# A change to a kernel

A Trainium2 kernel in raw Bass. Each change is traced through the code before it is run; then its result is given, and at the end why.

## The inputs

From the reference program:

~~~python
D_MODEL = 1024
BATCH = 1
SEQ = 256
DEPTH = 2
GRID_W = 64
CTX_LEN = 256
NA_HEAD_DIM = 64
NA_HEADS = (D_MODEL // 2) // NA_HEAD_DIM
NA_WIDTH = NA_HEADS * NA_HEAD_DIM
NA_KH = 8
NA_KW = 16
ML_HEAD_DIM = 128
ML_HEADS = (D_MODEL // 2) // ML_HEAD_DIM
ML_WIDTH = ML_HEADS * ML_HEAD_DIM
ML_CHUNK = 128
ML_GATE_CAP = 15.0
AB_IN_WIDTH = 3 * NA_WIDTH + 4 * ML_WIDTH + 4 * ML_HEADS
RW_HEAD_DIM = 64
RW_HEADS = D_MODEL // RW_HEAD_DIM
RW_DECAY_LORA = 64
RW_AAA_LORA = 64
RW_GATE_LORA = 160
RW_GN_EPS = 64e-5
D_FF = 4 * D_MODEL
ROPE_BASE = 10000.0
NORM_EPS = 1e-6
N_EVEN = (DEPTH + 1) // 2
N_ODD = DEPTH // 2
BLOCK = 128
D_FF_2 = 2816
EPS = 1e-6
SB_HEADS = 8
SB_HEAD_DIM = 64
SB_WIDTH = SB_HEADS * SB_HEAD_DIM
SG_GROUPS = 8
SG_GROUP_DIM = 64
SG_WIDTH = SG_GROUPS * SG_GROUP_DIM
SG_CHUNK = 128
EVEN_IN = 3 * SB_WIDTH + 2 * SG_WIDTH
EVEN_MIX = SB_WIDTH + SG_WIDTH
MLA_HEADS = 16
MLA_NOPE = 64
MLA_ROPE = 32
MLA_QK = MLA_NOPE + MLA_ROPE
MLA_V = 64
MLA_Q_LORA = 512
def setup_inputs(seed=0):
    out = dict(first_inputs(seed))
    for name, value in second_inputs(seed + 1).items():
        if name != "x":
            out[name + "_2"] = value
    return out
def setup_inputs(seed=0):
    import zlib
    import numpy as np
    out = dict(_drawn_inputs(seed))
    spreads = {}
    factors = {'na_q_norm': 8.0,
     'na_k_norm': 8.0,
     'na_rpb': 8.0,
     'ml_head_norm': 8.0,
     'rw_w1': 8.0,
     'rw_w2': 8.0,
     'rw_a0': 7.715,
     'rw_lnx_w': 6.427,
     'rw_lnx_b': 8.0,
     'ffn_pre_norm_2': 5.851,
     'mix_norm_2': 4.069,
     'sgu_ln_gain_2': 8.0,
     'sgu_ln_bias_2': 8.0,
     'mla_q_lora_gain_2': 8.0,
     'mla_kv_lora_gain_2': 8.0,
     'mla_q_gain_2': 8.0,
     'mla_k_gain_2': 8.0,
     'xmem_norm_2': 8.0,
     'xmem_mem_norm_2': 8.0,
     'xmem_q_gain_2': 8.0,
     'xmem_k_gain_2': 8.0,
     'ffn_post_norm_2': 7.003}
    for name, (base, spread) in spreads.items():
        noise = np.random.default_rng([zlib.crc32(name.encode()), seed]).standard_normal(out[name].shape)
        drawn = base * np.exp(spread * noise) if base else spread * noise
        out[name] = jnp.asarray(drawn.astype(out[name].dtype))
    for name, factor in factors.items():
        out[name] = (out[name] * factor).astype(out[name].dtype)
    return out
~~~

## The kernel

This version passes the check below. Parts that the changes do not touch are left out, as marked.

~~~python
from contextlib import ExitStack
from itertools import chain
import numpy as np
import concourse.bass as bass
from concourse import mybir
ALU = mybir.AluOpType
ACT = mybir.ActivationFunctionType
F32 = mybir.dt.float32
F32R = mybir.dt.float32r
I32 = mybir.dt.int32
AX = mybir.AxisListType
P = 128
# ... lines 13 to 83 left out
    def wait_ge(self, sem, value):
        if self.passed.get(sem.name, 0) < value:
            self.eng.wait_ge(sem, value)
            self.passed[sem.name] = value
def bidir_dual_stack(nc, a, out, scratch_mod, scratch_rpb, noted):
    const_at, n_const = constant_columns()
    with ExitStack() as ctx:
        def sb(name, shape, dt=F32):
            return ctx.enter_context(nc.sbuf_tensor(name, shape, dt))
        sems, count, now, stages, own, tiles = {}, {}, {}, {}, {}, {}
        def sem(name):
            if name not in sems:
                sems[name] = ctx.enter_context(nc.semaphore(name))
            return sems[name]
        def stage(side, name):
            stages[side.name] = name
# ... lines 100 to 104 left out
        def up(side, event=None):
            name = f"{stages[side.name]}_by_{side.name}"
            own[side.name] = (add(name, 1, event), count[name])
            return own[side.name][0], 1
# ... lines 109 to 112 left out
        def when(event):
            if noted is None:
                return sem("uncounted"), 1
            name, value = noted[event]
            return sem(name), value
# ... lines 118 to 183 left out
        def plan_ada(layer, n0, ns):
            for n in range(n0, n0 + ns):
                plan((f"ada{layer}", n, 0), a["ada_w"][layer], KT, 512 * n, 512)
# ... lines 187 to 250 left out
        def raw_view(name):
            return ring[:, slab_at[name] % RING, :].rearrange("p (k n) -> p k n", k=8)
        def low_view(name):
# ... lines 254 to 256 left out
        def high_act(act, name, halves=(0, 1)):
# ... lines 258 to 262 left out
            for h in halves:
                k = slice(4 * h, min(4 * h + 4, rows))
                nc.scalar.copy(high_view(name)[:, k, :], raw_view(name)[:, k, :]).then_inc(*up(act, ("high", name, h)))
        def low_dve(dve, name, h):
            stage(dve, "split")
            k = slice(4 * h, min(4 * h + 4, slab_rows(name)))
            dve.wait_ge(*when(("high", name, h)))
            nc.vector.tensor_tensor(low_view(name)[:, k, :], raw_view(name)[:, k, :],
                                    high_view(name).bitcast(F32)[:, k, :], ALU.subtract)\
                .then_inc(*up(dve, ("low", name, h)))
# ... lines 273 to 279 left out
        def parts(name):
            high, low = high_view(name), low_view(name)
            return ((high, 0), (high, 1), (low, 0))
        def rows3_pe(pe, name, lhs, kt, n_total, banks, tiles=(0, 1), first=0, key=None, hidden=None):
            stage(pe, "rows")
            for n in range(first, n_total // 512):
                for k0 in range(0, kt, 8):
                    w = (name, n, k0 // 8)
                    nk = min(8, kt - k0)
                    for t in range(2):
# ... lines 290 to 292 left out
                        for k in range(nk):
# ... lines 294 to 297 left out
                            if k % 4 == 0:
                                pe.wait_ge(*when(("low", w, k // 4)))
# ... lines 300 to 424 left out
        def norm_out_act(act, key):
# ... lines 426 to 430 left out
            for k in range(KT):
# ... lines 432 to 441 left out
                if dest is not None:
                    ins.then_inc(*up(act, (key, "high", k)))
# ... lines 444 to 447 left out
        def norm_out_dve(dve, key):
# ... lines 449 to 451 left out
            for k in range(KT):
# ... lines 453 to 463 left out
                elif shift is None:
                    dve.wait_ge(*when((key, "high", 2 * b + 1)))
                    ins = nc.vector.scalar_tensor_tensor(dest[1][:, k, :], src_, scale[:, k:k + 1],
                                                         dest[0].bitcast(F32)[:, k, :], ALU.mult, ALU.subtract)
                else:
                    dve.wait_ge(*when((key, "high", 2 * b + 1)))
# ... lines 470 to 473 left out
                    ins = nc.vector.tensor_tensor(dest[1][:, k, :], full, dest[0].bitcast(F32)[:, k, :], ALU.subtract)
# ... lines 475 to 515 left out
        def first_mod_dve(dve):
# ... lines 517 to 529 left out
            def low_x(k):
                dve.wait_ge(*when(("first high", k)))
                nc.vector.tensor_tensor(hT_parts[:, k, :], hT[:, k, :], ab_high_x.bitcast(F32)[:, k, :], ALU.subtract)\
                    .then_inc(*up(dve, ("first", "low", k)))
# ... lines 534 to 538 left out
        def first_high_act(act):
            stage(act, "norm")
            for k in range(KT):
                act.wait_ge(*when(("first", k)))
                nc.scalar.copy(ab_high_x[:, k, :], hT[:, k, :]).then_inc(*up(act, ("first high", k)))
# ... lines 544 to 620 left out
        def bias_pool(pool):
            stage(pool, "bias")
            pool.wait_ge(*when(("dma", "rpb")))
            pool.wait_ge(*when(("ada", "full", 0)))
            nc.gpsimd.dma_start(scratch_rpb, pad.unsqueeze(1).to_broadcast([56, 64, 127]))\
                .then_inc(landing("rpb rows"), 16)
            pool.wait_ge(*when(("dma", "rpb rows")))
            for r in range(4):
                qt, r2 = divmod(r, 2)
                nc.gpsimd.dma_start(nab[64 * r2:64 * r2 + 64, qt, :, :, :].rearrange("p a b c -> p (a b) c"), bass.AP(tensor=scratch_rpb.tensor, offset=(3 - r) * 8 * 64 * 127 + 63,
                                  ap=[[126, 64], [64 * 127, 32], [1, 64]]))\
                    .then_inc(landing("bias"), 16)
            pool.wait_ge(*when(("dma", "bias")))
            pool.wait_ge(*when(("dma", "const rest")))
            nc.gpsimd.tensor_tensor(
                nab.rearrange("p a b c d -> p (a b c) d"),
                nab.rearrange("p a b c d -> p (a b c) d"),
                cst("window_add").unsqueeze(1).to_broadcast([P, 64, 64]), ALU.add).then_inc(*up(pool, "bias ready"))
            pool.wait_ge(*latest(pool))
        def ada_bias_pool(pool, part):
            layer, n0, ns, base = ADA_PARTS[part]
            for v in range(2):
                nc.gpsimd.dma_start(adab[base + v:base + 4 * ns:4, :],
                                    a["ada_b"][layer, 512 * n0:512 * (n0 + ns)].rearrange("(i f) -> i f", f=512))\
                    .then_inc(landing(f"ada_b {part}"), 16)
        def late_bias_pool(pool):
            stage(pool, "bias")
            layer, n0, ns, base = ADA_PARTS[2]
            pool.wait_ge(*when(("mod", "turned", 0)))
            nc.gpsimd.memset(adab[base:base + 4 * ns, :], 0.0).then_inc(*up(pool))
            pool.wait_ge(*latest(pool))
            ada_bias_pool(pool, 2)
        def setup_pe(pe):
            pe.wait_ge(*when(("dma", "const")))
            for i, (rows, ev) in enumerate(((ROWS_A, "vec_a"), (ROWS_B, "vec_b"))):
                pe.wait_ge(*when(("dma", ev)))
                pe.wait_ge(*bank(i, ("vec", i)))
                n = rows["rows"]
                nc.tensor.transpose(psum[:, i, 0:n], sc[0:n, i, 0:P], ident[0:n, 0:n]).then_inc(*up(pe, ("vec", "turned", i)))
        def setup_dve(dve):
            for i, (col, rows) in enumerate(((colA, ROWS_A), (colB, ROWS_B))):
                dve.wait_ge(*when(("vec", "turned", i)))
                n = rows["rows"]
                nc.vector.tensor_copy(col[:, 0:n], psum[:, i, 0:n]).then_inc(*up(dve, ("read", ("vec", i))))
                dve.wait_ge(*latest(dve))
        def setup_act(act):
            act.wait_ge(*when(("read", ("vec", 1))))
            act.wait_ge(*when("csil zero"))
            for i, name in enumerate(("c", "c_ctx")):
                nc.scalar.activation(silu[:, :, i], colB[:, ROWS_B[name]:ROWS_B[name] + 8], ACT.Silu).then_inc(*up(act))
                act.wait_ge(*latest(act))
            nc.scalar.copy(csil_parts[:, :, 28:30], silu).then_inc(*up(act, "silu high"))
        def silu_low_dve(dve):
            stage(dve, "setup")
            dve.wait_ge(*when("silu high"))
            nc.vector.tensor_tensor(csil_parts[:, :, 30:32], silu, csil[:, :, 28:30], ALU.subtract)\
                .then_inc(*up(dve, "silu c"))
        ADA_PARTS = ((0, 0, 4, 0), (0, 4, 8, 32), (1, 0, 4, 0), (1, 4, 8, 64))
        ADA_BANK = (2, 6, 7, 0)
        ADA_FIRST = (None, 0, 32, 48)
        def ada_slab(g):
            return ("ada0", 4 + g // 4, 0) if g < 32 else ("ada1", g // 4 - 8, 0)
        def ada_quarter(view, g):
            return view(ada_slab(g))[:, 2 * (g % 4):2 * (g % 4) + 2, :]
        def ada_high_at(g):
            return area(1024 * (g % 4) if g < 48 else (16400, 20496)[g % 2], 2, 512, rounded=True)
        def ada_high_act(act, g):
            held = stages[act.name]
            stage(act, "ada_split")
            act.wait_ge(*when(("slab", slab_at[ada_slab(g)])))
            if g < 4:
                act.wait_ge(*when(("qk", "turned", 7)))
            elif g < 48:
                act.wait_ge(*when(("ada quarter", g - 4)))
            elif g < 50:
                act.wait_ge(*when("gate columns full"))
            else:
                act.wait_ge(*when(("ada quarter", g - 2)))
            nc.scalar.copy(ada_high_at(g), ada_quarter(raw_view, g)).then_inc(*up(act, ("ada high", g)))
            stage(act, held)
        def ada_low_dve(dve, g):
            held = stages[dve.name]
            stage(dve, "ada_split")
            dve.wait_ge(*when(("ada high", g)))
# ... lines 705 to 717 stand in the diff
            return 3 * (u + 1) // 2 - 3 * u // 2
        def ada_matmuls(pe, part):
            layer, n0, ns, base = ADA_PARTS[part]
            rows = psum[0:4 * ns, ADA_BANK[part], :]
            stage(pe, "ada")
            pe.wait_ge(*bank(ADA_BANK[part], ("ada", part)))
            pe.wait_ge(*when("silu c"))
            pe.wait_ge(*when(("dma", f"ada_b {part}")))
            pe.wait_ge(*when(("dma", "const")))
            at = slice(base, base + 4 * ns)
            nc.tensor.matmul(rows, ident[at, at], adab[at, :], start=True, stop=False)
            for i in range(ns):
                name = (f"ada{layer}", n0 + i, 0)
                live = slice(28 - 4 * i, 28 - 4 * i + 4 * ns)
                for q in range(4):
                    stage(pe, "ada")
                    last = i == ns - 1 and q == 3
                    if part == 0:
                        s = slab(pe, name)
                        for k in (2 * q, 2 * q + 1):
                            ins = nc.tensor.matmul(rows, csil[:, k, live], s[:, k, :], start=False, stop=last and k == 7)
                    else:
                        g = ADA_FIRST[part] + 4 * i + q
                        pe.wait_ge(*when(("ada low", g)))
                        high, low = ada_high_at(g), ada_quarter(low_view, g)
                        for j in range(2):
                            for w in (high, low):
                                ins = nc.tensor.matmul(rows, csil_parts[:, 2 * q + j, live], w[:, j, :], start=False,
                                                       stop=last and j == 1 and w is low)
                    if part or q == 3:
                        ins.then_inc(*up(pe, ("ada", "full", part) if last else None))
                        here = (f"ada_by_{pe.name}", count[f"ada_by_{pe.name}"])
                        if part:
                            now[("ada quarter", g)] = here
                        if q == 3:
                            now[("used", slab_at[name])] = here
                    yield
        def fill(pe, queue, n):
            held = stages[pe.name]
            for _ in range(n):
                next(queue, None)
            stage(pe, held)
        def ada_rows_act(act, part):
            stage(act, "ada")
            layer, n0, ns, base = ADA_PARTS[part]
            act.wait_ge(*when(("ada", "full", part)))
            nc.scalar.copy(adab[base:base + 4 * ns, :], psum[0:4 * ns, ADA_BANK[part], :])\
                .then_inc(*up(act, ("read", ("ada", part))))
            also(("ada", "rows", part), ("read", ("ada", part)))
        def ada_turn_pe(pe, part, b):
            stage(pe, "ada")
            layer, n0, ns, base = ADA_PARTS[part]
            at = slice(base, base + 4 * ns)
            pe.wait_ge(*when(("ada", "rows", part)))
            pe.wait_ge(*bank(b, ("mod", part)))
            for j in range(4):
                ins = nc.tensor.matmul(psum[:, b, 2 * ns * j:2 * ns * j + 2 * ns], adab[at, P * j:P * j + P],
                                       cst("pairsum")[at, 0:2 * ns], start=True, stop=True)
            ins.then_inc(*up(pe, ("mod", "turned", part)))
        def ada_sum_pe(pe, part, b):
            stage(pe, "ada")
            layer, n0, ns, base = ADA_PARTS[part]
            at = slice(base, base + 4 * ns)
            pe.wait_ge(*bank(b, ("sum", part)))
            nc.tensor.matmul(psum[0:2 * ns, b, :], cst("pairsum")[at, 0:2 * ns], adab[at, :], start=True, stop=True)\
                .then_inc(*up(pe, ("sum", "full", part)))
        def ada_sum_act(act, part, b):
            stage(act, "ada")
            layer, n0, ns, base = ADA_PARTS[part]
            act.wait_ge(*when(("sum", "full", part)))
            nc.scalar.copy(adab[base:base + 2 * ns, :], psum[0:2 * ns, b, :]).then_inc(*up(act, ("read", ("sum", part))))
            also(("ada", "sums", part), ("read", ("sum", part)))
        def ada_turn_dve(dve, part, b):
            stage(dve, "ada")
            layer, n0, ns, base = ADA_PARTS[part]
            dve.wait_ge(*when(("mod", "turned", part)))
            src = psum[:, b, 0:8 * ns].rearrange("p (j i v) -> p v i j", j=4, v=2)
            for v in range(2):
                at = 48 * v + 4 * n0
                ins = nc.vector.tensor_copy(modcol[:, layer, at:at + 4 * ns].rearrange("p (i j) -> p i j", j=4), src[:, v])
                ins.then_inc(*up(dve, ("read", ("mod", part)) if v else None))
            dve.wait_ge(*latest(dve))
        def ada_store_pool(pool, part):
            stage(pool, "ada")
            layer, n0, ns, base = ADA_PARTS[part]
            pool.wait_ge(*when(("ada", "sums", part)))
# ... lines 804 to 827 left out
        def ab_raw(n, h):
            v = raw_view(("ab_in", n, 0))
            return v[:, :, P:2 * P] if n == 7 else v[:, 4 * h:4 * h + 4, :]
        def ab_low(n, h):
            v = low_view(("ab_in", n, 0))
            return v[:, :, P:2 * P] if n == 7 else v[:, 4 * h:4 * h + 4, :]
        def ab_high_at(n, h):
            if n == 7:
                return low_view(("ab_in", 7, 0))[:, :, 2 * P:3 * P]
            return ab_high[h]
        def ab_high_act(act, n, h):
# ... lines 839 to 844 left out
            nc.scalar.copy(ab_high_at(n, h), ab_raw(n, h)).then_inc(*up(act, ("ab high", n, h)))
        def ab_low_dve(dve, n, h):
            stage(dve, "ab_split")
            dve.wait_ge(*when(("ab high", n, h)))
            nc.vector.tensor_tensor(ab_low(n, h), ab_raw(n, h), ab_high_at(n, h).bitcast(F32), ALU.subtract)\
                .then_inc(*up(dve, ("ab low", n, h)))
        def ab_pad_dve(dve):
            stage(dve, "ab_split")
            dve.wait_ge(*when(("slab", slab_at[("ab_in", 7, 0)])))
            v = raw_view(("ab_in", 7, 0))
# ... lines 855 to 859 left out
        def ab_in_pe(pe):
            stage(pe, "ab")
            for i, n in enumerate(AB_ORDER):
                for h in range(1 if n == 7 else 2):
                    pe.wait_ge(*when(("ab low", n, h)))
                    high, low = ab_high_at(n, h), ab_low(n, h)
                    if n == 7:
                        pe.wait_ge(*bank(4, "gates"))
                        for k in range(KT):
                            for j, (w, y) in enumerate(((high, ab_high_x), (high, hT_parts), (low, ab_high_x))):
# ... lines 870 to 875 left out
                    for k in range(4 * h, 4 * h + 4):
                        if i == 0:
                            pe.wait_ge(*when(("first", "low", k)))
                        for t in range(4):
# ... lines 880 to 883 left out
                            for j, (w, y) in enumerate(((high, ab_high_x), (high, hT_parts), (low, ab_high_x))):
# ... lines 885 to 1026 left out
        def att_dve(dve, key, units, scale, probs=True, after_first=(), mem_after={}, rows=None, split=None):
# ... lines 1028 to 1070 left out
            for step, i in unit_tick(len(units), maximum, normalise):
# ... lines 1072 to 1075 left out
                if step is normalise and split is not None:
                    for g in split(i):
                        ada_low_dve(dve, g)
# ... lines 1079 to 1120 left out
        def out_high_act(act, name, k, n):
            held = stages[act.name]
            act.wait_ge(*latest(act))
            stage(act, "out")
            nc.scalar.copy(out_high[:, k:k + n, :], hT[:, k:k + n, 0:256]).then_inc(*up(act, (name, "high", k + n - 1)))
            for j in range(n - 1):
                also((name, "high", k + j), (name, "high", k + n - 1))
            stage(act, held)
        def out_low_dve(dve, name, k, n=1):
            held = stages[dve.name]
            stage(dve, "out")
            dve.wait_ge(*when((name, "high", k + n - 1)))
            nc.vector.tensor_tensor(hT_parts[:, k:k + n, 0:256], hT[:, k:k + n, 0:256],
                                    out_high.bitcast(F32)[:, k:k + n, :], ALU.subtract)\
# ... lines 1135 to 1137 left out
            stage(dve, held)
# ... lines 1139 to 1218 left out
        def decay_dve(dve):
# ... lines 1220 to 1225 left out
            for z in range(2):
                for t in range(4):
                    s = slice(P * t, P * t + P)
                    nc.vector.tensor_tensor_scan(scan_view(gb[0:4, z, s], z), mlD[0:4, 0, 0:128],
                                                        scan_view(gl[0:4, z, s], z), 0.0, ALU.add, ALU.subtract).then_inc(*up(dve))
                    dve.wait_ge(*latest(dve))
            for z in range(2):
                nc.vector.scalar_tensor_tensor(gi[0:4, z, :], capped[2 * z], 15.0, gb[0:4, z, :],
                                                      ALU.mult, ALU.subtract).then_inc(*up(dve))
                dve.wait_ge(*latest(dve))
            for j in range(4):
                for z in range(2):
# ... lines 1238 to 1247 left out
                    nc.vector.tensor_scalar(gw[0:4, z, s], gi[0:4, z, s], gm[0:4, z, last:last + 1], None,
                                                   ALU.subtract).then_inc(*up(dve))
                    dve.wait_ge(*latest(dve))
                    nc.vector.tensor_scalar(gv[0:4, z, s], gm[0:4, z, s], m0, None, ALU.subtract).then_inc(*up(dve))
# ... lines 1252 to 1282 left out
            dve.wait_ge(*latest(dve))
        def rope_pool(pool):
            stage(pool, "rope")
            for event in [("read", ("ab_in", n, t)) for n in (3, 4) for t in range(2)]:
                pool.wait_ge(*when(event))
            for t in range(4):
                pool.wait_ge(*when(("ab_in", "full", 6, t)))
            for y in (qb, kb):
                for t in range(2):
                    v = y[:, t, :].rearrange("p (h c u f) -> p h c u f", h=4, c=2, u=2)
                    c = cst("cos2d")[:, 64 * t:64 * t + 64].rearrange("p (c f) -> p c f", c=2)
                    s = cst("sin2d")[:, 64 * t:64 * t + 64].rearrange("p (c f) -> p c f", c=2)
                    tmp = [hT[:, 4 + j, 0:256].rearrange("p (h c f) -> p h c f", h=4, c=2) for j in range(4)]
                    for c_ in range(2):
                        for j, (half_, w) in enumerate(((0, c), (1, s), (0, s), (1, c))):
                            nc.gpsimd.tensor_tensor(tmp[j][:, :, c_, :], v[:, :, c_, half_, :],
                                                           w[:, c_, :].unsqueeze(1).to_broadcast([P, 4, 32]), ALU.mult).then_inc(*up(pool))
                            pool.wait_ge(*latest(pool))
                        nc.gpsimd.tensor_tensor(v[:, :, c_, 0, :], tmp[0][:, :, c_, :], tmp[1][:, :, c_, :],
                                                       ALU.subtract).then_inc(*up(pool))
                        pool.wait_ge(*latest(pool))
                        nc.gpsimd.tensor_tensor(v[:, :, c_, 1, :], tmp[2][:, :, c_, :], tmp[3][:, :, c_, :],
                                                       ALU.add).then_inc(*up(pool, ("roped", t)))
                        pool.wait_ge(*latest(pool))
            nc.gpsimd.memset(vb[:, :, :, 128:129], 1.0).then_inc(*up(pool, "v ones"))
            pool.wait_ge(*latest(pool))
        def mlT_pe(pe):
            stage(pe, "mlT")
            pe.wait_ge(*when(("roped", 1)))
            for event in [("read", ("ab_in", n, t)) for n in (3, 4) for t in range(4)]:
                pe.wait_ge(*when(event))
            for i in range(8):
                pe.wait_ge(*bank(4 + i % 4, ("mlT", i)))
                for h in range(4):
                    ins = nc.tensor.transpose(psum[:, 4 + i % 4, P * h:P * h + P],
                                              (qb, kb)[i % 2][:, i // 2, P * h:P * h + P], ident)
                ins.then_inc(*up(pe, ("mlT", "full", i)))
        def mlT_act(act):
            stage(act, "mlT")
            act.wait_ge(*when(("qk", "turned", 7)))
            act.wait_ge(*when(("ada", "full", 2)))
            for i in range(8):
                act.wait_ge(*when(("mlT", "full", i)))
                nc.scalar.copy((qbT, kbT)[i % 2][:, :, P * (i // 2):P * (i // 2) + P],
                                      psum[:, 4 + i % 4, :].rearrange("p (f t) -> p f t", f=4)).then_inc(*up(act, ("read", ("mlT", i))))
        def ml_pe(pe, queue):
            stage(pe, "ml")
            pe.wait_ge(*when(("read", ("mlT", 7))))
            pe.wait_ge(*when("v ones"))
            sel = cst("select4").rearrange("p (h m) -> p h m", h=4)
            for h in range(4):
                pe.wait_ge(*bank(1, ("ml", "S", h)))
                for t in range(4):
                    ins = nc.tensor.matmul(psum[:, 1, P * t:P * t + P], kbT[:, h, P * t:P * t + P],
                                           qbT[:, h, P * t:P * t + P], start=True, stop=True)
                ins.then_inc(*up(pe, ("ml", "S full", h)))
                for z in range(2):
                    pe.wait_ge(*bank(2 + z, ("ml", "M", h, z)))
                    nc.tensor.matmul(psum[:, 2 + z, :], sel[0:4, h, :], gm[0:4, z, :], start=True, stop=True).then_inc(*up(pe, ("ml", "M full", h, z)))
                for j in range(4):
                    for z in range(2):
                        t = ORDER[z][j]
                        i = 4 * h + j
                        b = 4 + z + 2 * (j % 2)
                        s = slice(P * t, P * t + P)
                        pe.wait_ge(*bank(b, ("ml", "P", i, z)))
                        if j == 0:
                            pe.wait_ge(*when(("ml", "W", h, z)))
                            pe.wait_ge(*when(("ml", "K", h, z)))
                        nc.tensor.matmul(psum[:, b, 0:129], mlW[:, z, s], vb[:, t, h, :], start=True, stop=True)
                        nc.tensor.matmul(psum[:, b, 258:387], mlK[:, z, s], vb[:, t, h, :], start=True, stop=True)
                        pe.wait_ge(*when(("ml", "state", i, z)))
                        nc.tensor.matmul(psum[:, b, 129:258], qbT[:, h, s], mlC[:, z, :], start=True, stop=True).then_inc(*up(pe, ("ml", "P full", i, z)))
                        fill(pe, queue, 1)
        def ml_act(act):
            stage(act, "ml")
            for h in range(4):
                for z in range(2):
                    act.wait_ge(*when(("ml", "D", h, z)))
                    nc.scalar.activation(mlD[:, z, :], mlD[:, z, :], ACT.Exp, scale=-1.0).then_inc(*up(act, ("ml", "E", h, z)))
# ... lines 1363 to 1373 stand in the diff
            pool.wait_ge(*when(("read", "gate columns")))
            pool.wait_ge(*when(("roped", 1)))
            for h in range(4):
                for z in range(2):
                    if h:
                        pool.wait_ge(*when(("ml", "P full", 4 * h - 1, z)))
                    for t in range(4):
# ... lines 1381 to 1388 stand in the diff
            for h in range(4):
                for z in range(2):
                    dve.wait_ge(*when(("ml", "M full", h, z)))
                    for t in range(4):
                        nc.vector.tensor_scalar(mlD[:, z, P * t:P * t + P], psum[:, 2 + z, P * t:P * t + P],
                                                       mlc[:, 0, z, t, h:h + 1], 0.0, ALU.subtract, ALU.max).then_inc(*up(dve, ("ml", "D", h, z)))
                    also(("read", ("ml", "M", h, z)), ("ml", "D", h, z))
                for z in range(2):
                    dve.wait_ge(*when(("ml", "E", h, z)))
                    dve.wait_ge(*when(("ml", "S full", h)))
                    if h:
                        dve.wait_ge(*when(("ml", "P full", 4 * h - 1, z)))
                    nc.vector.tensor_tensor(mlD[:, z, :].rearrange("p (t s) -> p t s", t=4),
                                                   mlD[:, z, :].rearrange("p (t s) -> p t s", t=4),
                                                   mask[z].unsqueeze(1).to_broadcast([P, 4, P]), ALU.mult).then_inc(*up(dve))
                    dve.wait_ge(*latest(dve))
                    nc.vector.tensor_tensor(mlW[:, z, :], psum[:, 1, :], mlD[:, z, :], ALU.mult).then_inc(*up(dve, ("ml", "W", h, z)))
                    dve.wait_ge(*latest(dve))
                    nc.vector.memset(mlC[:, z, :], 0.0).then_inc(*up(dve, ("ml", "state", 4 * h, z)))
                    dve.wait_ge(*latest(dve))
                also(("read", ("ml", "S", h)), ("ml", "W", h, 1))
                for j in range(4):
                    for z in range(2):
# ... lines 1412 to 1417 stand in the diff
                        y, den = mlY[:, z, :], stat[:, 128 + z:129 + z]
                        dve.wait_ge(*when(("ml", "P full", i, z)))
                        if j < 3:
                            nc.vector.scalar_tensor_tensor(mlC[:, z, :], mlC[:, z, :], dec[:, h, z, t:t + 1],
                                                                  psum[:, b, 258:387], ALU.mult, ALU.add).then_inc(*up(dve, ("ml", "state", i + 1, z)))
                            dve.wait_ge(*latest(dve))
                        nc.vector.tensor_scalar(y, psum[:, b, 129:258], mlc[:, 2, z, t, h:h + 1], None, ALU.mult).then_inc(*up(dve))
                        dve.wait_ge(*latest(dve))
                        nc.vector.tensor_tensor(y, psum[:, b, 0:129], y, ALU.add).then_inc(*up(dve, ("read", ("ml", "P", i, z))))
                        dve.wait_ge(*latest(dve))
                        nc.vector.tensor_scalar(den, y[:, 128:129], -1.0, mlc[:, 3, z, t, h:h + 1],
                                                       ALU.mult, ALU.max).then_inc(*up(dve))
                        dve.wait_ge(*latest(dve))
                        nc.vector.tensor_tensor(den, den, y[:, 128:129], ALU.max).then_inc(*up(dve))
                        dve.wait_ge(*latest(dve))
                        nc.vector.reciprocal(den, den).then_inc(*up(dve))
                        dve.wait_ge(*latest(dve))
                        seen_first = ORDER[0].index(t) < ORDER[1].index(t) or (ORDER[0].index(t) == ORDER[1].index(t))
                        first = (z == 0) if seen_first else (z == 1)
                        if first:
                            nc.vector.tensor_scalar(hs[:, t, h, :], y[:, 0:128], den, None, ALU.mult).then_inc(*up(dve))
                            dve.wait_ge(*latest(dve))
                        else:
                            nc.vector.scalar_tensor_tensor(hs[:, t, h, :], y[:, 0:128], den, hs[:, t, h, :],
                                                                  ALU.mult, ALU.add).then_inc(*up(dve, ("ml", "h", i, z)))
                            dve.wait_ge(*latest(dve))
                for k in ((0,), (1, 2), (3,), ())[h]:
                    cat_low_dve(dve, k)
                stage(dve, "ml")
        def merge_dve(dve):
            stage(dve, "merge")
            for t in range(4):
                nc.vector.tensor_tensor(sc[:, t % 2, :].rearrange("p (h d) -> p h d", h=4), hs[:, t], hs[:, t],
                                               ALU.mult).then_inc(*up(dve))
                dve.wait_ge(*latest(dve))
                nc.vector.tensor_reduce(stat[:, 16 + 4 * t:20 + 4 * t],
                                               sc[:, t % 2, :].rearrange("p (h d) -> p h d", h=4), AX.X, ALU.add).then_inc(*up(dve, ("merge", "squares")))
                dve.wait_ge(*latest(dve))
            dve.wait_ge(*when(("merge", "rstd")))
            for t in range(4):
                nc.vector.tensor_tensor(hs[:, t], hs[:, t],
                                               stat[:, 16 + 4 * t:20 + 4 * t].unsqueeze(2).to_broadcast([P, 4, P]), ALU.mult).then_inc(*up(dve))
                dve.wait_ge(*latest(dve))
                nc.vector.tensor_tensor(hs[:, t], hs[:, t], so[:, t, :].rearrange("p (h d) -> p h d", h=4),
                                               ALU.mult).then_inc(*up(dve, ("merge", "gated", t)))
                dve.wait_ge(*latest(dve))
            for t in range(4):
                dve.wait_ge(*when(("merge high", t)))
                for h in range(4):
                    at = ROWS_A["head_norm"] + h
                    nc.vector.scalar_tensor_tensor(hT_parts[:, 4 + h, P * t:P * t + P], psum[:, t, P * h:P * h + P],
                                                   colA[:, at:at + 1], cat_high[1].bitcast(F32)[:, h, P * t:P * t + P],
                                                   ALU.mult, ALU.subtract).then_inc(*up(dve, ("merge low", t)))
                also(("read", ("merge", t)), ("merge low", t))
        def merge_act(act):
            stage(act, "merge")
            for t in range(4):
                act.wait_ge(*when(("merge", "turned", t)))
                for h in range(4):
                    at = ROWS_A["head_norm"] + h
                    nc.scalar.activation(cat_high[1][:, h, P * t:P * t + P], psum[:, t, P * h:P * h + P], ACT.Copy,
                                         scale=colA[:, at:at + 1]).then_inc(*up(act, ("merge high", t)))
        def merge_pool(pool):
            stage(pool, "merge")
            pool.wait_ge(*when(("merge", "squares")))
            nc.gpsimd.tensor_scalar(stat[:, 16:32], stat[:, 16:32], 1.0 / 128, EPS, ALU.mult, ALU.add).then_inc(*up(pool))
            pool.wait_ge(*latest(pool))
            nc.gpsimd.tensor_tensor(stat[:, 16:32], stat[:, 16:32], half[:, 0:16], ALU.pow).then_inc(*up(pool, ("merge", "rstd")))
            pool.wait_ge(*latest(pool))
        def merge_pe(pe):
            stage(pe, "merge")
            for t in range(4):
                pe.wait_ge(*when(("merge", "gated", t)))
                pe.wait_ge(*bank(t, ("merge", t)))
                for h in range(4):
                    ins = nc.tensor.transpose(psum[:, t, P * h:P * h + P], hs[:, t, h, :], ident)
                ins.then_inc(*up(pe, ("merge", "turned", t)))
        def gated_rows_dve(dve, name, tiles, banks, gates, tags, norm={}):
            stage(dve, "gated")
            for event in [("dma", tag) for tag in tags]:
# ... lines 1498 to 1516 left out
        def cat_high_act(act):
            stage(act, "cat")
            act.wait_ge(*when(("mlT", "full", 7)))
            nc.scalar.copy(cat_high[0], hT[:, 0:4, :]).then_inc(*up(act, "cat high"))
        def cat_low_dve(dve, k):
            stage(dve, "cat")
            dve.wait_ge(*when("cat high"))
            nc.vector.tensor_tensor(hT_parts[:, k, :], hT[:, k, :], cat_high[0].bitcast(F32)[:, k, :], ALU.subtract)\
                .then_inc(*up(dve, ("cat low", k)))
        def ab_out_half(view, n, h):
            return view(("ab_out", n, 0))[:, 4 * h:4 * h + 4, :]
        def ab_out_high_act(act, n, h):
            stage(act, "ab_out split")
            act.wait_ge(*when(("slab", slab_at[("ab_out", n, 0)])))
            act.wait_ge(*when("gate columns full"))
            if (n, h) == (1, 0):
                act.wait_ge(*when(("ml", "M full", 3, 1)))
            if (n, h) == (1, 1):
                act.wait_ge(*when(("ml", "W", 3, 1)))
            nc.scalar.copy(ab_out_high[n, h], ab_out_half(raw_view, n, h)).then_inc(*up(act, ("ab_out high", n, h)))
        def ab_out_low_dve(dve, n, h):
            stage(dve, "ab_out split")
            dve.wait_ge(*when(("ab_out high", n, h)))
            nc.vector.tensor_tensor(ab_out_half(low_view, n, h), ab_out_half(raw_view, n, h),
                                    ab_out_high[n, h].bitcast(F32), ALU.subtract).then_inc(*up(dve, ("ab_out low", n, h)))
        def ab_out_pe(pe, n, h):
            stage(pe, "ab_out")
            pe.wait_ge(*when(("ab_out low", n, h)))
            high, low = ab_out_high[n, h], ab_out_half(low_view, n, h)
            for t in range(4):
# ... lines 1547 to 1549 left out
                else:
                    pe.wait_ge(*when(("merge low", t)))
                tile = slice(P * t, P * t + P)
                for k in range(4):
                    if h == 0:
                        pe.wait_ge(*when(("cat low", k)))
                    y, z = cat_high[h][:, k, tile], hT_parts[:, 4 * h + k, tile]
                    for i, (l, r) in enumerate(((y, high), (z, high), (y, low))):
# ... lines 1558 to 1568 left out
        def mlp_pe(pe, name, src, tiles, key):
            stage(pe, "mlp")
            for kind, n, g in MLP_ORDER:
                w = (f"{name}_{kind}", n, g)
                if kind == "up":
                    for unit in (2 * n, 2 * n + 1):
                        b = unit % 4
                        pe.wait_ge(*bank(b, (name, unit)))
                        for j in range(2):
                            at = 256 * (unit % 2) + P * j
                            for k in range(KT):
                                pe.wait_ge(*when(((key, "part"), k)))
                                if k % 4 == 0:
                                    pe.wait_ge(*when(("low", w, k // 4)))
# ... lines 1583 to 1591 left out
                else:
                    for t in range(2):
# ... lines 1594 to 1596 left out
                        for k in range(8):
                            pe.wait_ge(*when((name, "hidden", 4 * g + k // 2)))
                            if k % 4 == 0:
                                pe.wait_ge(*when(("low", w, k // 4)))
# ... lines 1601 to 1628 left out
        def mlp_dve(dve, name, following=()):
            names = mlp_slabs(name)
            low_slabs(dve, names[len(AHEAD[name]):2])
            for m, (kind, n, g) in enumerate(MLP_ORDER):
                if kind == "up":
                    stage(dve, "mlp")
                    for unit in (2 * n, 2 * n + 1):
                        g_, at = unit // 4, 2 * (unit % 4)
                        t = sc[:, unit % 2, :]
                        high, low = [v[:, at:at + 2, :].rearrange("p a b -> p (a b)") for v in hid_groups[g_ % 2]]
# ... lines 1639 to 1644 left out
                        nc.vector.tensor_copy(high, t).then_inc(*up(dve))
                        dve.wait_ge(*latest(dve))
                        nc.vector.tensor_tensor(low, t, high.bitcast(F32), ALU.subtract)\
# ... lines 1648 to 1735 left out
        def mix_dve(dve):
            h = hTf.rearrange("p (g t) -> p g t", t=256)
            def shift(half):
# ... lines 1739 to 1746 left out
                nc.vector.scalar_tensor_tensor(ss, ss, 0.5, hh, ALU.mult, ALU.subtract).then_inc(*up(dve))
# ... lines 1748 to 1990 left out
        def prep_dve(dve, f, tick):
# ... lines 1992 to 2016 left out
            if tick in (2, 5):
# ... lines 2018 to 2020 left out
                nc.vector.tensor_tensor(t[2], t[3], t[0], ALU.subtract).then_inc(*up(dve, ("decay sums", f, z)))
# ... lines 2022 to 2457 left out
        def swiglu_pe(pe, key):
            stage(pe, "swiglu")
            for n in range(11):
                w = (key + "_gu", n, 0)
                for part in range(2):
                    b = 2 * (n % 2) + part
                    pe.wait_ge(*bank(b, (key, "gu", n, part)))
                    for j in range(2):
                        at = 256 * part + P * j
                        for k in range(KT):
                            pe.wait_ge(*when(((key, "part"), k)))
                            if k % 4 == 0:
                                pe.wait_ge(*when(("low", w, k // 4)))
# ... lines 2471 to 2491 left out
        def swiglu_dve(dve, key, following=(), norm=None):
            names = ffn_slabs(key)
            low_slabs(dve, names[len(AHEAD[key]):2])
            for n in range(11):
# ... lines 2496 to 2499 left out
                high, low = [v[:, 2 * n:2 * n + 2, :].rearrange("p a b -> p (a b)") for v in hid_parts]
# ... lines 2501 to 2503 left out
                nc.vector.tensor_copy(high, t).then_inc(*up(dve))
                dve.wait_ge(*latest(dve))
                nc.vector.tensor_tensor(low, t, high.bitcast(F32), ALU.subtract).then_inc(*up(dve, (key, "hidden", n)))
# ... lines 2507 to 2538 left out
        def even_in_pe(pe):
            stage(pe, "even")
            for n in range(2):
                w = ("sbg_in", n, 0)
                for j in range(4):
                    pe.wait_ge(*bank(j, ("sbg", n, j)))
                    for k in range(KT):
                        pe.wait_ge(*when((("mix0", "part"), k)))
                        if k % 4 == 0:
                            pe.wait_ge(*when(("low", w, k // 4)))
# ... lines 2549 to 2582 left out
        def even_gate_dve(dve):
# ... lines 2584 to 2603 left out
            for t in range(2):
                nc.vector.tensor_scalar(eg[:, t, :], eg[:, t, :], m[:, t:t + 1], None, ALU.subtract).then_inc(*up(dve))
# ... lines 2606 to 2657 left out
        def stick_act(act):
# ... lines 2659 to 2672 left out
            def out(i):
# ... lines 2674 to 2679 left out
                if i in (6, 8, 10, 12):
                    n, half_ = divmod(i // 2 - 3, 2)
                    high_act(act, ("sbg_out", n, 0), (half_,))
# ... lines 2683 to 2749 left out
        def angles_dve(dve):
# ... lines 2751 to 2763 left out
            nc.vector.tensor_scalar(n, n, 12582912.0, None, ALU.subtract).then_inc(*up(dve))
# ... lines 2765 to 2834 left out
        def mla_dve(dve):
# ... lines 2836 to 2880 left out
            for y in range(2):
                for t in range(2):
# ... lines 2883 to 2900 left out
                    nc.vector.tensor_tensor(x1, tmp[0], tmp[1], ALU.subtract).then_inc(*up(dve))
# ... lines 2902 to 3040 left out
        def _(eng):
# ... lines 3042 to 3044 left out
            ada = [ada_matmuls(pe, part) for part in range(4)]
            fill(pe, ada[0], 8)
            first_turn_pe(pe, "L0a")
            fill(pe, ada[0], 4)
            first_turn_pe(pe, "C0a")
            fill(pe, ada[0], 4)
            fill(pe, ada[0], 1)
# ... lines 3052 to 3054 left out
            ada_next = chain(ada[1], ada[2])
# ... lines 3056 to 3063 left out
            ml_pe(pe, ada[3])
            fill(pe, ada[3], 1)
# ... lines 3066 to 3118 left out
        def _(eng):
# ... lines 3120 to 3141 left out
            ab_out_high_act(act, 1, 0)
            merge_act(act)
            ab_out_high_act(act, 1, 1)
# ... lines 3145 to 3238 left out
        def _(eng):
# ... lines 3240 to 3254 left out
            for g in ada_ahead(13):
                ada_low_dve(dve, g)
# ... lines 3257 to 3264 left out
            for half_ in range(2):
                ab_out_low_dve(dve, 1, half_)
# ... lines 3267 to 3438 left out
~~~

## The check

Each version is built for the chip and then run in the instruction-level simulator with its race detector on. The run must end, and the outputs must be finite and agree with the reference within bounds. A version can fail by a data race, a semaphore race, a deadlock, NaN or inf, wrong values, a read of memory that it has not written, or a refusal by the build. The simulator fills memory that was never written with NaN and refuses most reads of bytes that still belong to an earlier tile.

## Change 1, to the kernel above

~~~diff
--- before.py
+++ after.py
@@ -705,13 +705,6 @@
             nc.vector.tensor_tensor(ada_quarter(low_view, g), ada_quarter(raw_view, g),
                                     ada_high_at(g).bitcast(F32), ALU.subtract).then_inc(*up(dve, ("ada low", g)))
             stage(dve, held)
-        def ada_low_pool(pool, g):
-            held = stages[pool.name]
-            stage(pool, "ada_split")
-            pool.wait_ge(*when(("ada high", g)))
-            nc.gpsimd.tensor_tensor(ada_quarter(low_view, g), ada_quarter(raw_view, g),
-                                    ada_high_at(g).bitcast(F32), ALU.subtract).then_inc(*up(pool, ("ada low", g)))
-            stage(pool, held)
         def ada_ahead(u):
             return range(min(48, 3 * u // 2 + 4), min(48, 3 * (u + 1) // 2 + 4))
         def ada_each(u):
@@ -1363,11 +1356,12 @@
                     act.wait_ge(*latest(act))
                 for g in range(48 + 8 * h, 56 + 8 * h):
                     ada_high_act(act, g)
+                    if g in (75, 77):
+                        ab_out_high_act(act, 0, g // 77)
+                        stage(act, "ml")
                 if h == 0:
                     cat_high_act(act)
                     stage(act, "ml")
-            for half_ in range(2):
-                ab_out_high_act(act, 0, half_)
         def ml_pool(pool):
             stage(pool, "ml")
             pool.wait_ge(*when("v ones"))
@@ -1381,8 +1375,6 @@
                         nc.gpsimd.tensor_scalar(mlK[:, z, P * t:P * t + P], kb[:, t, P * h:P * h + P],
                                                         mlc[:, 1, z, t, h:h + 1], None, ALU.mult).then_inc(*up(pool, ("ml", "K", h, z)))
                         pool.wait_ge(*latest(pool))
-                for g in range(48 + 8 * h, 56 + 8 * h):
-                    ada_low_pool(pool, g)
         def ml_dve(dve):
             stage(dve, "ml")
             mask = (cst("st_fwd"), cst("st_bwd"))
@@ -1412,6 +1404,7 @@
                         t = ORDER[z][j]
                         i = 4 * h + j
                         b = 4 + z + 2 * (j % 2)
+                        ada_low_dve(dve, 48 + 8 * h + 2 * j + z)
                         if h == 3 and z == 0 and j >= 2:
                             ab_out_low_dve(dve, 0, j - 2)
                             stage(dve, "ml")
~~~

### Trace

1. The diff, hunk by hunk.
 - Hunk 1 deletes `ada_low_pool`, the GpSimd form of raw minus high for a slab quarter, which signals `("ada low", g)`.
 - Hunk 2 moves `ab_out_high_act(act, 0, half)` from the end of `ml_act` to after g = 75 and g = 77. It touches `ab_out_high[0, h]`, the slab wait and the Act stage name.
 - Hunk 3 removes the loop of `ada_low_pool` calls for g = 48..79 from `ml_pool`.
 - Hunk 4 adds `ada_low_dve(dve, 48 + 8 * h + 2 * j + z)` at the head of each (h, j, z) trip of `ml_dve`.
 - No PSUM bank or shape changes.

2. Coverage of `("ada low", g)`. The index 48 + 8h + 2j + z gives 48, 49, 50 for the first trips. It gives 64 for h=2, j=0, z=0 and 79 for h=3, j=3, z=1, so each of 48..79 appears once. Part 3 in `ADA_PARTS` is `(1, 4, 8, 64)` with `ADA_FIRST` 48: 8 slabs times 4 quarters, also 48..79. Nothing is produced twice and nothing is missed. Any other caller of `ada_low_pool` would be in left-out lines; the printed callers are gone.

3. Legality of the new Vector instruction. Its operands are the same kinds that `ada_low_dve` already takes for g < 48: two SBUF inputs and an SBUF output. Views such as `raw_view` take all partitions from 0, so both inputs start in one quadrant. The Trainium skill's hang condition for two Vector instructions requires inputs starting in different quadrants, so it does not arise.

4. Does the inserted instruction spoil a `latest(dve)` wait? `up` sets `own` to the ada subtraction. Before j=0, z=0 the last op is the `mlC` memset, followed by `dve.wait_ge(*latest(dve))`. Every trip ends with a wait after its `hs` write. So each earlier dependent result was waited for before `own` moved. The skill warns that same-engine read-after-write needs a semaphore, and those waits remain. The subtraction's result is read by PE, which waits on `("ada low", g)`. `held` restores stage "ml", so `("ml", "state", ...)` keeps its semaphore.

5. Deadlock across Act, Vector and PE, first trips (h=0). Vector issues D for z=0,1, then waits E. Act runs both Exps, then high 48 and 49, which wait on "gate columns full", then high 50, which waits quarter 48. Vector trip (0,0): low 48, then waits P full (0,0). PE: P(0,0), fill quarter 48 (needs low 48, already issued), P(0,1), quarter 49. Vector trip (0,1): low 49 before waiting P full (0,1). Trip j=1, z=0: low 50 needs high 50, which needs quarter 48, which PE runs right after P(0,0). P(1,0) needs `("ml", "state", 1, 0)`, written in trip j=0. No cycle.

6. Middle, the turn from h=0 to h=1. Act's high 55 needs quarter 53, which follows P(2,1) and low 53, both available during trip j=2. Act's E(1,z) follows high 55 and `cat_high_act`, which waits only for `mlT`. PE reaches M full (1,z) after quarter 55, whose low is issued in trip j=3, z=1 before that trip waits P full (3,1). Vector then does D(1,z). The chain advances.

7. Last h, with the moved copies. 75 // 77 = 0 and 77 // 77 = 1, so halves 0 and 1 are issued once each. Act order is high 72..75, ab_out half 0, high 76, 77, ab_out half 1, high 78, 79. Vector trip j=2, z=0 does low 76, then `ab_out_low_dve(dve, 0, 0)`: both producers are ahead on Act. Trip j=3, z=0 does low 78, then half 1: Act issues half 1 before high 78. Had the copies stayed last, half 0 would need high 79 and quarter 77, but PE quarter 76 comes after P(14,0), needing low 76, and quarter 77 needs low 77 from trip j=2, z=1, behind the half 0 wait. That would be a cycle, and the move removes it.

8. Can the moved copy wait for a slab that is not yet loadable? It waits `("slab", slab_at[("ab_out", 0, 0)])`; plan order and `RING` are left out. Quarters 72..75 belong to the slab i=6, which PE marks used at quarter 75. Suppose the ab_out slab must reuse that slot. Quarter 75 needs low 75 (trip j=1, z=1, high 75 already issued) and P(13,1), whose state comes from trip j=0, z=1. None of these sits behind the copy. Only reuse of the last ada slab's slot would close a cycle; it needs the ab_out slab to trail that one by the whole ring, which nothing printed suggests.

9. Does the earlier copy overwrite something live? Act previously had quarter 77 behind it and now has quarter 73 (half 0) or 75 (half 1). What PE's P matmuls read between those points, `mlW`, `mlK`, `mlC`, `qbT`, `vb`, is still read through P(15,1), after quarter 77. Broad sharing with those would already have conflicted in the passing version. The ada high slots for 78 and 79 were likewise live at the old copy. The printed guard, `"gate columns full"`, travels with the copy. The exact address of `ab_out_high[0, h]` is left out.

10. Reuse of the two ada high slots: high g+2 waits `("ada quarter", g)`, and that PE matmul waits `("ada low", g)`. The Vector read is therefore finished before Act overwrites. The subtraction itself waits high g, so Act's raw read is done even if low and raw share bytes. Closed.

11. Waits removed from Pool. `ml_pool` lost waits on `("ada high", g)`. The `mlK` rewrite still has `("ml", "P full", 4 * h - 1, z)`, which covers its last reader on the in-order PE. `merge_pool` waits on `("merge", "squares")`, and `ada_store_pool` on its sums event. Other Pool work is left out.

12. Semaphores. Vector's ada signals go onto `ada_split_by_` its own name, single producer and in order. After each moved copy `stage(act, "ml")` restores E's semaphore; the later `ab_out_high_act(act, 1, 0)` sets its own stage.

13. Weighing. The riskiest new access is the earlier write of `ab_out_high[0, 0]`; its carried guard and the liveness argument in step 9 close it as far as printed lines allow. The new blocking order on Vector is acyclic by steps 5 to 7. The forecast is a pass, with residual risk in unseen slab order and addresses.

Verdict before the run: it passes the check (chance of passing: 87 in 100).

### Result

The version passed the check. It also gave the right result on a Trainium2 chip.

## Why change 1 passed

A near version deadlocked:

~~~text
DeadlockException: Deadlock detected!
simulate(): machine quiescent with 54 timeline(s) still parked — deadlock:
  core 0 I-122: parked on SemWait { wait: SyncWait { sync_type: semaphore, id: 106, ant_name: Some("ada_by_pe"), wait_mode: sem_ge_imm, wait_value: Some(88), wait_reg: None }, receive_overhead_ns: 0 }
  core 0 I-21243: parked on SemWait { wait: SyncWait { sync_type: semaphore, id: 106, ant_name: Some("ada_by_pe"), wait_mode: sem_ge_imm, wait_value: Some(86), wait_reg: None }, receive_overhead_ns: 8 }
[cut]
~~~

From that version to this one:

~~~diff
--- before.py
+++ after.py
@@ -1357,9 +1357,10 @@
                 for g in range(48 + 8 * h, 56 + 8 * h):
                     ada_high_act(act, g)
+                    if g in (75, 77):
+                        ab_out_high_act(act, 0, g // 77)
+                        stage(act, "ml")
                 if h == 0:
                     cat_high_act(act)
                     stage(act, "ml")
-            for half_ in range(2):
-                ab_out_high_act(act, 0, half_)
         def ml_pool(pool):
             stage(pool, "ml")
~~~

The tightest spot is h = 3 of `ml_dve`. The trip j = 2, z = 0 issues low 76, then blocks in `ab_out_low_dve(dve, 0, 0)`. Low 77 is issued only in the next trip, behind that wait.

The line that keeps this safe is `if g in (75, 77):`. Act issues half 0 after high 75, which waits for quarter 73, and half 1 after high 77, which waits for quarter 75. The lows for 73 and 75 are issued in trips j = 0 and j = 1, before Vector blocks. Half 1 also precedes high 78.

The near version issued both copies after high 79. By `act.wait_ge(*when(("ada quarter", g - 2)))`, high 79 waits for quarter 77. Quarter 77 on PE waits for low 77, low 77 is behind Vector's wait for half 0, and half 0 is behind high 79: a cycle.

The message shows waits on "ada_by_pe" for 86 and 88. They are likely Act's wait for quarter 77 and a wait for quarter 79, two increments later; the message names neither instruction, and some increments of that semaphore lie in left-out lines.

The rule comes from the code: each queue issues in order, so a wait holds back every later producer on its queue.

The trace in hindsight. The forecast was right. Step 7 decided it: it placed half 0 before high 76, and also derived the cycle that the near version then ran into. Recounted, its indices hold: P(14,0) is h = 3, j = 2, and quarter 77 is fed in trip j = 2, z = 1. Step 8 (slab order and `RING`) and step 9 (the address of `ab_out_high[0, 0]`) rested on left-out lines; step 3 took the start partition of `ada_high_at` partly on trust. The clean simulator run settles these for the checker, and the correct chip run is the separate evidence for the chip.

To carry over. When work moves onto a queue that also waits inside its loop, list for each such wait everything its producer queue issues first, and check that none of it needs an instruction the waiting queue has still to issue.
